# A change to a kernel

A Trainium2 kernel in Tile. Each change is traced through the code before it is run; then its result is given, and at the end why.

## The reference

~~~python
import jax
import jax.numpy as jnp
from jax import lax
import numpy as np
D_MODEL = 1024
BATCH = 1
SEQ = 1024
DEPTH = 1
GRID_W = 64
CTX_LEN = 256
N_HEADS = 8
HEAD_DIM = 64
ATTN_W = N_HEADS * HEAD_DIM
WIN_ROWS_MAX = 8
WIN_COLS = 16
FOURIER_GROUPS = 4
FOURIER_GROUP_DIM = 64
FOURIER_W = FOURIER_GROUPS * FOURIER_GROUP_DIM
CONV_W = 256
CONV_K = 31
N_BRANCHES = 3
NORM_EPS = 1e-6
IN_SIZES = (ATTN_W,) * 4 + (FOURIER_W,) * 2 + (CONV_W,) * 3 + (D_MODEL,) * N_BRANCHES
IN_W = sum(IN_SIZES)
kernel_name = 'hybrid_natten_fourier_conformer_prefix_block'
def rms_norm(x, g):
    xf = x.astype(jnp.float32)
    y = xf * lax.rsqrt(jnp.mean(xf * xf, axis=-1, keepdims=True) + NORM_EPS)
    return (y * g.astype(jnp.float32)).astype(x.dtype)
def layer_norm(x, g, b):
    xf = x.astype(jnp.float32)
    xc = xf - jnp.mean(xf, axis=-1, keepdims=True)
    var = jnp.mean(xc * xc, axis=-1, keepdims=True)
    y = xc * lax.rsqrt(var + NORM_EPS) * g.astype(jnp.float32) + b.astype(jnp.float32)
    return y.astype(x.dtype)
def split_in(p):
    return jnp.split(p, np.cumsum(IN_SIZES)[:-1].tolist(), axis=-1)
def heads(t):
    return t.reshape(t.shape[0], t.shape[1], N_HEADS, HEAD_DIM)
def context_attention(q, k, v):
    s = jnp.einsum('bqhd,bkhd->bhqk', q, k, preferred_element_type=jnp.float32) * (HEAD_DIM ** -0.5)
    p = jax.nn.softmax(s, axis=-1).astype(v.dtype)
    return jnp.einsum('bhqk,bkhd->bqhd', p, v)
def neighbourhood_attention(q, k, v, k_ctx, v_ctx, rpb):
    B, S, H, Dh = q.shape
    rows = S // GRID_W
    kr = min(WIN_ROWS_MAX, rows)
    nw = kr * WIN_COLS
    scale = Dh ** -0.5
    cols = jnp.arange(GRID_W)
    col_start = jnp.clip(cols - WIN_COLS // 2, 0, GRID_W - WIN_COLS)
    key_cols = col_start[:, None] + jnp.arange(WIN_COLS)
    dc_idx = key_cols - cols[:, None] + (WIN_COLS - 1)
    q_rows = jnp.moveaxis(q.reshape(B, rows, GRID_W, H, Dh), 1, 0)
    def one_row(args):
        r, q_r = args
        row_start = jnp.clip(r - kr // 2, 0, rows - kr)
        key_rows = row_start + jnp.arange(kr)
        tok = (key_rows[None, :, None] * GRID_W + key_cols[:, None, :]).reshape(-1)
        k_w = jnp.take(k, tok, axis=1).reshape(B, GRID_W, nw, H, Dh)
        v_w = jnp.take(v, tok, axis=1).reshape(B, GRID_W, nw, H, Dh)
        dr_idx = key_rows - r + (WIN_ROWS_MAX - 1)
        bias = rpb[:, dr_idx[None, :, None], dc_idx[:, None, :]].reshape(H, GRID_W, nw)
        s_win = jnp.einsum('bqhd,bqkhd->bhqk', q_r, k_w, preferred_element_type=jnp.float32) * scale + bias
        s_ctx = jnp.einsum('bqhd,blhd->bhql', q_r, k_ctx, preferred_element_type=jnp.float32) * scale
        p = jax.nn.softmax(jnp.concatenate([s_win, s_ctx], axis=-1), axis=-1).astype(v.dtype)
        return (jnp.einsum('bhqk,bqkhd->bqhd', p[..., :nw], v_w)
                + jnp.einsum('bhql,blhd->bqhd', p[..., nw:], v_ctx))
    out = lax.map(one_row, (jnp.arange(rows), q_rows))
    return jnp.moveaxis(out, 0, 1).reshape(B, S, H, Dh)
def fourier_mix(u):
    B, N, _ = u.shape
    ug = u.astype(jnp.float32).reshape(B, N, FOURIER_GROUPS, FOURIER_GROUP_DIM)
    f = jnp.fft.fftn(ug, axes=(1, 3), norm='ortho').real
    return f.reshape(B, N, FOURIER_W).astype(u.dtype)
def conv_module(c_a, c_b, w_dw, b_dw, ln_g, ln_b, w_pw):
    u = c_a * jax.nn.sigmoid(c_b)
    u = lax.conv_general_dilated(u, w_dw[:, None, :], window_strides=(1,),
                                 padding=[(CONV_K // 2, CONV_K // 2)],
                                 dimension_numbers=('NWC', 'WIO', 'NWC'),
                                 feature_group_count=CONV_W) + b_dw
    u = jax.nn.silu(layer_norm(u, ln_g, ln_b))
    return u @ w_pw
def branch_tail(attn_o, g_a, u_f, g_f, c_a, c_b, g_c, s_a, s_f, s_c,
                w_four, conv_dw, conv_db, ln_g, ln_b, w_pw, p_attn, p_four, p_conv, w_out):
    B, N = attn_o.shape[:2]
    y_a = (attn_o.reshape(B, N, ATTN_W) * jax.nn.silu(g_a)) @ p_attn
    y_f = ((fourier_mix(u_f) @ w_four) * jax.nn.silu(g_f)) @ p_four
    y_c = (conv_module(c_a, c_b, conv_dw, conv_db, ln_g, ln_b, w_pw) * jax.nn.silu(g_c)) @ p_conv
    merged = jax.nn.sigmoid(s_a) * y_a + jax.nn.sigmoid(s_f) * y_f + jax.nn.sigmoid(s_c) * y_c
    return merged @ w_out
def setup_inputs(seed: int = 0) -> dict:
    key = jax.random.key(seed)
    ks = jax.random.split(key, 20)
    def nrm(k, shape, s):
        return jax.random.normal(k, shape, jnp.float32) * s
    return {
        'x': nrm(ks[0], (BATCH, SEQ, D_MODEL), 1.0),
        'c': nrm(ks[1], (BATCH, D_MODEL), 1.0),
        'ctx': nrm(ks[2], (BATCH, CTX_LEN, D_MODEL), 1.0),
        'c_ctx': nrm(ks[3], (D_MODEL,), 1.0),
        'w_mod': nrm(ks[4], (DEPTH, D_MODEL, 3 * D_MODEL), 0.5 * D_MODEL ** -0.5),
        'b_mod': nrm(ks[5], (DEPTH, 3 * D_MODEL), 0.01),
        'g_pre': 1.0 + nrm(ks[6], (DEPTH, D_MODEL), 0.02),
        'g_post': 1.0 + nrm(ks[7], (DEPTH, D_MODEL), 0.02),
        'w_in': nrm(ks[8], (DEPTH, D_MODEL, IN_W), D_MODEL ** -0.5),
        'rpb': nrm(ks[9], (DEPTH, N_HEADS, 2 * WIN_ROWS_MAX - 1, 2 * WIN_COLS - 1), 0.5),
        'w_four': nrm(ks[10], (DEPTH, FOURIER_W, FOURIER_W), FOURIER_W ** -0.5),
        'conv_dw': nrm(ks[11], (DEPTH, CONV_K, CONV_W), CONV_K ** -0.5),
        'conv_db': nrm(ks[12], (DEPTH, CONV_W), 0.01),
        'conv_ln_g': 1.0 + nrm(ks[13], (DEPTH, CONV_W), 0.02),
        'conv_ln_b': nrm(ks[14], (DEPTH, CONV_W), 0.01),
        'w_pw': nrm(ks[15], (DEPTH, CONV_W, CONV_W), CONV_W ** -0.5),
        'p_attn': nrm(ks[16], (DEPTH, ATTN_W, D_MODEL), ATTN_W ** -0.5),
        'p_four': nrm(ks[17], (DEPTH, FOURIER_W, D_MODEL), FOURIER_W ** -0.5),
        'p_conv': nrm(ks[18], (DEPTH, CONV_W, D_MODEL), CONV_W ** -0.5),
        'w_out': nrm(ks[19], (DEPTH, D_MODEL, D_MODEL), D_MODEL ** -0.5),
    }
def reference(x, c, ctx, c_ctx, w_mod, b_mod, g_pre, g_post, w_in, rpb, w_four,
              conv_dw, conv_db, conv_ln_g, conv_ln_b, w_pw, p_attn, p_four, p_conv, w_out):
    sc = jax.nn.silu(c)
    sc_ctx = jax.nn.silu(c_ctx)
    for l in range(DEPTH):
        tail_w = (w_four[l], conv_dw[l], conv_db[l], conv_ln_g[l], conv_ln_b[l], w_pw[l],
                  p_attn[l], p_four[l], p_conv[l], w_out[l])
        shift, scale, gate = jnp.split(sc @ w_mod[l] + b_mod[l], 3, axis=-1)
        shift_c, scale_c, gate_c = jnp.split(sc_ctx @ w_mod[l] + b_mod[l], 3, axis=-1)
        h = rms_norm(x, g_pre[l]) * (1.0 + scale[:, None, :]) + shift[:, None, :]
        hc = rms_norm(ctx, g_pre[l]) * (1.0 + scale_c) + shift_c
        update_ctx = l < DEPTH - 1
        if update_ctx:
            qc, kc, vc, *rest_c = split_in(hc @ w_in[l])
        else:
            kc, vc = jnp.split(hc @ w_in[l][:, ATTN_W:3 * ATTN_W], 2, axis=-1)
        kc, vc = heads(kc), heads(vc)
        q, k, v, *rest = split_in(h @ w_in[l])
        attn = neighbourhood_attention(heads(q), heads(k), heads(v), kc, vc, rpb[l])
        y = branch_tail(attn, *rest, *tail_w)
        x = x + gate[:, None, :] * rms_norm(y, g_post[l])
        if update_ctx:
            attn_c = context_attention(heads(qc), kc, vc)
            yc = branch_tail(attn_c, *rest_c, *tail_w)
            ctx = ctx + gate_c * rms_norm(yc, g_post[l])
    return x
_drawn_inputs = setup_inputs
def setup_inputs(seed=0):
    import zlib
    import numpy as np
    out = dict(_drawn_inputs(seed))
    spreads = {}
    factors = {'b_mod': 5.172,
     'g_pre': 6.523,
     'g_post': 25.982,
     'rpb': 5.323,
     'conv_db': 50.985,
     'conv_ln_g': 39.654,
     'conv_ln_b': 64.0}
    for name, (base, spread) in spreads.items():
        noise = np.random.default_rng([zlib.crc32(name.encode()), seed]).standard_normal(out[name].shape)
        drawn = base * np.exp(spread * noise) if base else spread * noise
        out[name] = jnp.asarray(drawn.astype(out[name].dtype))
    for name, factor in factors.items():
        out[name] = (out[name] * factor).astype(out[name].dtype)
    return out
~~~

## The kernel

This version passes the check below. Parts that the changes do not touch are left out, as marked.

~~~python
import math
from contextlib import ExitStack
import numpy as np
import concourse.bass as bass
import concourse.tile as tile
from concourse import mybir
from concourse._compat import with_exitstack
from concourse.masks import make_identity
F32 = mybir.dt.float32
F32R = mybir.dt.float32r
BF16 = mybir.dt.bfloat16
AF = mybir.ActivationFunctionType
ALU = mybir.AluOpType
PSUM = bass.MemoryType.PSUM
DRAM = bass.MemoryType.DRAM
P = 128
D = 1024
T = 1024
TC = 256
KT = D // P
EPS = 1e-6
NEG = -1.0e30
GW = 64
ROWS = T // GW
# ... lines 25 to 29 left out
Q0, K0, V0, GA0, UF0, GF0, CA0, CB0, GC0, SA0, SF0, SC0 = (
# ... lines 31 to 36 left out
def f32(ap):
    return ap.bitcast(F32)
@with_exitstack
def block_kernel(ctx: ExitStack, tc: tile.TileContext, x, ctxt, cvec, cctx, wmodt, wgate,
                 rows2, cols, w_in, rpbp, w_four, w_pw, pst, w_out, masks, bdc, bds, dcos, dsin, out):
    nc = tc.nc
    pe, act, dve, pool, sp = nc.tensor, nc.scalar, nc.vector, nc.gpsimd, nc.sync
    def after(later, earlier):
        tc.add_manual_dep(later.ins, earlier.ins.name,
                          mybir.DependencyInfo(mybir.DependencyClass.NoSync, mybir.DependencyReason.DATA),
                          reason="issue order")
    def pools(stack, **kw):
# ... lines 49 to 55 stand in the diff
    wp = ctx.enter_context(tc.tile_pool(name="wp", bufs=2))
    hstack = ctx.enter_context(ExitStack())
    hp = pools(hstack, name="hp", bufs=1)
    colt = cst.tile([P, NCOL], F32, name="colt")
    sp.dma_start(colt, cols)
    ident = cst.tile([P, P], F32, name="ident")
    make_identity(nc, ident)
    mhalf = cst.tile([P, 1], F32, name="mhalf")
    pool.memset(mhalf, -0.5)
    ones = cst.tile([P, P], F32, name="ones")
# ... lines 66 to 73 stand in the diff
    held = []
    state = {"raw": 0, "spl": 0}
    def wreq(ap, k, n, parts=1):
        wq.append([ap, k, n, None, None, None, parts])
        return len(wq) - 1
    def emit_raw(i):
        while state["raw"] <= min(i, len(wq) - 1):
            e = wq[state["raw"]]
            t = wp.tile([P, e[1], e[2]], F32, tag="raw", bufs=2, name=f"raw{state['raw']}")
            sp.dma_start(t, e[0])
            e[3] = t
            state["raw"] += 1
    def emit_split(i):
        while state["spl"] <= min(i, len(wq) - 1):
# ... lines 88 to 93 stand in the diff
                ks = slice(i * e[1] // e[6], (i + 1) * e[1] // e[6])
                ops = split(e[3][:, ks], e[4][:, ks], e[5][:, ks])
                for op, prev in zip(ops, held):
                    after(op, prev)
            state["spl"] += 1
    def wget(i):
        emit_split(i)
        emit_raw(i + 1)
        emit_split(i + 1)
        emit_raw(i + 2)
        return wq[i][4], wq[i][5]
    def wcol(c0, parts=1):
        return wreq(w_in[:, c0:c0 + P].rearrange("(k p) c -> p k c", p=P), KT, P, parts)
    def mm3(ps, wh, wl, mh, ml, start, stop, **kw):
        pe.matmul(ps, wh, mh, start=start, stop=False, **kw)
        pe.matmul(ps, wh, ml, start=False, stop=False, **kw)
        pe.matmul(ps, wl, mh, start=False, stop=stop, **kw)
    def tokens_half(pm, wh, wl, half):
        ps = pm.tile([P, 512], F32, tag="m", name="ps")
        s = slice(half * 512, half * 512 + 512)
        for k in range(KT):
            mm3(ps, wh[:, k], wl[:, k], hh[k][:, s], hl[k][:, s], k == 0, k == KT - 1)
            if k % 2 == 1 and k < KT - 1:
                yield None
        yield ps
    def run(gen):
        ps = None
        for v in gen:
            if v is not None:
                ps = v
        return ps
    st = ExitStack()
    stm = ExitStack()
    p0 = pools(stm, name="p0", bufs=1)
    pz = pools(stm, name="pz", bufs=2)
    ps0 = pools(st, name="ps0", bufs=1, space=PSUM)
    pst0 = pools(st, name="pst0", bufs=2, space=PSUM)
    def silu_row(src, tag):
        r = pz.tile([P, D], F32, tag="wmod", name=f"sr_{tag}", bufs=NB)[0:1]
        sp.dma_start(r, src)
# ... lines 134 to 153 left out
        for s, dst in ((0, sv[:, kt:kt + 1]), (1, m)):
# ... lines 155 to 188 left out
        w0[k] = [pz.tile([P, 384], F32R, tag=f"w0{x}", name=f"w0{x}", bufs=3) for x in "hl"]
# ... lines 190 to 196 left out
        act.activation(h32, tp, AF.Identity, scale=av[:, k:k + 1], bias=sv[:, k:k + 1])
# ... lines 198 to 207 left out
    for k in range(KT):
# ... lines 209 to 218 left out
        else:
            for h in range(2):
                if k + 1 < KT:
                    held = h_part(k + 1, h)
                c_part(k, h)
        if k >= LAG:
            after(modulation(k - LAG, xrow, avc, svc)[0], mods[min(k + 1, KT - 1)])
    for k in range(KT - LAG, KT):
        modulation(k, xrow, avc, svc)
    stm.close()
# ... lines 229 to 233 left out
    i_s = [[0, 0, 0] for _ in range(8)]
    i_v, i_kc, i_dft = [[0, 0], [0, 0]], [0] * 4, [[0, 0], [0, 0]]
    i_uf = [wcol(UF0 + c * P, 4) for c in range(2)]
    i_cb1 = wcol(CB0 + P)
    for n in range(2):
        i_v[n] = [wv(n, 0), wv(n, 1)]
        i_kc[2 * n] = wcol(K0 + 2 * n * P)
        i_kc[2 * n + 1] = wcol(K0 + (2 * n + 1) * P)
    for n in range(4):
        i_dft[n // 2][n % 2] = wdft((dcos, dsin)[n % 2], n // 2)
        if n < 3:
            i_s[n][1] = wcol(SF0 + n * P, 2)
    i_gf = [wcol(GF0 + c * P, 2) for c in range(2)]
    i_k, i_q, i_ga = [0] * 4, [0] * 4, [0] * 4
    i_k[0], i_q[0] = wcol(K0), wcol(Q0)
    i_s[3][1] = wcol(SF0 + 3 * P)
    i_gc = [wcol(GC0 + c * P) for c in range(2)]
    i_k[1] = wcol(K0 + P)
    i_p = [0] * 8
    plan = [["q1", "s0", "s1", "s2"], ["k2", "q2", "g0", "s3"], ["k3", "q3", "g1", "s4"],
            ["g2", "s5", "s6", "s7"]]
    for what in sum(plan, []) + ["g3"]:
        n = int(what[1])
        if what[0] == "k":
            i_k[n] = wcol(K0 + n * P)
        elif what[0] == "q":
            i_q[n] = wcol(Q0 + n * P)
        elif what[0] == "g":
# ... lines 262 to 271 stand in the diff
    sb = ExitStack()
    cva = pools(sb, name="cva", bufs=1, side="right")
    gt = pools(sb, name="gt", bufs=2, side="right")
    su = ExitStack()
    cv = pools(su, name="cv", bufs=1, side="right")
    u = [cv.tile([P, T + CONV_K - 1], F32, name=f"u{c}") for c in range(2)]
    cacc = [cva.tile([P, T], F32, name=f"cacc{c}") for c in range(2)]
    for c in range(2):
        pool.memset(u[c][:, 0:PADL], 0.0)
        pool.memset(u[c][:, PADL + T:], 0.0)
    def glu(c, h, ca, cb):
        th = gt.tile([P, 512], F32, tag="gth", name="th")
        act.activation(th, cb, AF.Tanh, scale=0.5)
        s = slice(PADL + h * 512, PADL + h * 512 + 512)
        dve.scalar_tensor_tensor(out=u[c][:, s], in0=th, scalar=1.0, in1=ca, op0=ALU.add, op1=ALU.mult)
    dwt = cst.tile([P, 2 * CONV_K], F32, name="dwt")
    dve.tensor_scalar(out=dwt, in0=colt[:, COL_DW:COL_DW + 2 * CONV_K], scalar1=0.5, scalar2=None, op0=ALU.mult)
    def conv_gen(c):
        for k in range(CONV_K):
            w = dwt[:, c * CONV_K + k:c * CONV_K + k + 1]
            if k == 0:
                dve.tensor_scalar(out=cacc[c], in0=u[c][:, 0:T], scalar1=w,
                                  scalar2=colt[:, COL_DB + c:COL_DB + c + 1], op0=ALU.mult, op1=ALU.add)
            else:
                tc.keep_in_program_order(dve.scalar_tensor_tensor(
                    out=cacc[c], in0=u[c][:, k:k + T], scalar=w, in1=cacc[c], op0=ALU.mult, op1=ALU.add))
            yield
# ... lines 299 to 301 left out
    for h in range(2):
        act.copy(ca1[h], c_ps[1][h])
    st.close()
    def conv_all():
        for c in range(2):
            yield from conv_gen(c)
    conv = conv_all()
    def taps(n):
        for _ in range(n):
            next(conv, None)
    man = ctx.enter_context(ExitStack())
    man.enter_context(tc.manual_schedule(engines={mybir.EngineType.PE}))
    emit_split(0)
    held = []
# ... lines 316 to 322 left out
    yf = [hcp.tile([P, T], F32, name=f"yf{m}") for m in range(2)]
# ... lines 324 to 327 left out
    pm = pools(bs, name="pmb", bufs=6, space=PSUM)
# ... lines 329 to 333 left out
    def gate_tile(wi, pmx, tmp, pre, post):
        wh, wl = wget(wi)
        for h in range(2):
            for ps in tokens_half(pmx, wh, wl, h):
                if ps is None:
                    yield
            th = tmp.tile([P, 512], F32, tag="gth", name="th")
            act.activation(th, ps, AF.Tanh, scale=0.5)
            dve.scalar_tensor_tensor(out=th, in0=th, scalar=1.0, in1=ps, op0=ALU.add, op1=ALU.mult)
            s = slice(h * 512, h * 512 + 512)
            pool.tensor_tensor(out=post(s), in0=pre(s), in1=th, op=ALU.mult)
            yield
    def col_tile(wi, use):
        wh, wl = wget(wi)
# ... lines 348 to 352 left out
    def value_part(ch, wi, tiles):
        wh, wl = wget(i_v[ch][wi])
# ... lines 355 to 372 left out
    def context_keys(p):
        wh, wl = wget(i_kc[p])
        ps = pm.tile([P, 256], F32, tag="m", name="ps")
# ... lines 376 to 381 left out
    def dft_part(ch, i, eo):
        wh, wl = wget(i_dft[ch][i])
        eo.append(pm.tile([P, 2, 256], F32, tag="m", name="eo"))
        for m in range(2):
            ms = slice(m * P, (m + 1) * P)
            for k in range(4):
                mm3(eo[i][:, m], ae[i][0][:, k, ms], ae[i][1][:, k, ms], wh[:, k], wl[:, k], k == 0, k == 3)
            yield
        if i == 0:
            return
        for m in range(2):
# ... lines 393 to 397 left out
            dve.tensor_tensor(out=yf[m][:, b:b + 256], in0=es, in1=pso, op=ALU.subtract)
            if ch == 0:
                dve.tensor_tensor(out=yf[m][:, T - 1:T - 256:-1], in0=es[:, 1:], in1=pso[:, 1:], op=ALU.add)
            else:
                dve.tensor_tensor(out=yf[m][:, T - 256:T - 512:-1], in0=es, in1=pso, op=ALU.add)
                pool.tensor_copy(yf[m][:, 512:513], edge[m][:, 1:2])
    def put_th(row):
        def use(h, v):
            th = gt.tile([P, 512], F32, tag="gth", name="th")
            act.activation(th, v, AF.Tanh, scale=0.5)
            sp.dma_start(thd[row][:, h * 512:h * 512 + 512], th)
        return use
    hb2 = {}
    def main_b():
        for c in range(2):
            yield from col_tile(i_uf[c], lambda h, v: act.copy(uts[c][:, h * 512:h * 512 + 512], v))
        yield from col_tile(i_cb1, lambda h, v: glu(1, h, ca1[h], v))
        for ch in range(2):
            tiles = [pm.tile([P, 2, 256], F32, tag="m", name="ps") for _ in range(5)]
            for wi in range(2):
                yield from value_part(ch, wi, tiles)
            for p in range(2):
                yield from context_keys(2 * ch + p)
        for n in range(4):
            if n % 2 == 0:
                eo = []
            yield from dft_part(n // 2, n % 2, eo)
            if n < 3:
# ... lines 426 to 432 stand in the diff
        for _ in range(n):
            next(main, None)
            tap["acc"] += tap["rate"]
            while tap["acc"] >= 1.0:
                tap["acc"] -= 1.0
                taps(1)
    cxs = ExitStack()
    cx = pools(cxs, name="cx", bufs=1)
    cz = pools(cxs, name="cz", bufs=2)
    cts = [normed(ctxt, i, cx, cz, "junk") for i in range(2)]
    adv(8)
    for k in range(KT):
# ... lines 445 to 449 left out
        act.activation(h32, tp, AF.Identity, scale=avc[:, k:k + 1], bias=svc[:, k:k + 1])
        split(h32, ch_[k], cl_[k])
    cxs.close()
    tap["rate"] = 0.7
    fs_ = ExitStack()
    bp = pools(fs_, name="bp", bufs=1)
    b2 = pools(fs_, name="b2", bufs=2)
    hb2["p"] = b2
    def half_load(src, shape, tag, bp, b2, rtag=None):
        r = b2.tile(shape, F32, tag=rtag or f"cr{tag}", name=f"r_{tag}", bufs=2 if rtag else 1)
        sp.dma_start(r, src)
        hi = bp.tile(shape, F32R, name=f"h_{tag}")
        lo = bp.tile(shape, F32R, name=f"l_{tag}")
        split(r, hi, lo)
        return hi, lo
    wfh, wfl = half_load(w_four.rearrange("(k p) c -> p k c", p=P), [P, 2, 256], "wf", bp, b2)
# ... lines 466 to 468 left out
    def fold(c):
# ... lines 470 to 472 left out
        rev = ut[:, T - 1:512:-1]
        dve.tensor_tensor(out=e32[:, 1:], in0=ut[:, 1:512], in1=rev, op=ALU.add)
# ... lines 475 to 483 left out
    def fold_alt(c):
# ... lines 485 to 490 left out
        ah, al = bp.tile([P, 2], F32R, name=f"ah{c}"), bp.tile([P, 2], F32R, name=f"al{c}")
# ... lines 492 to 508 left out
    for si, (f, nm) in enumerate(((ef, "a"), (of, "b"))):
# ... lines 510 to 523 left out
        ps = pt_.tile([P, 2], F32, tag="t", name="ps")
# ... lines 525 to 532 left out
    for _ in main:
# ... lines 534 to 542 left out
    at = ExitStack()
# ... lines 544 to 548 left out
    pm = pools(at, name="pmc", bufs=2, space=PSUM)
# ... lines 550 to 555 left out
    def k_tile(p):
        kst = a1.tile([P, 2, T], F32R, tag="kst", name="kst", bufs=2)
        wh, wl = wget(i_k[p])
        for h in range(2):
            for v in tokens_half(pm, wh, wl, h):
                if v is not None:
                    put_k(kst, v, slice(h * 512, h * 512 + 512))
                yield
        kv[p] = [kst, [], None]
    def q_tile(p):
        wh, wl = wget(i_q[p])
        for h in range(2):
            qd = a1.tile([P, 2, 2, 4, P], F32R, tag="qd", name="qd", bufs=3)
            for v in tokens_half(pm, wh, wl, h):
                if v is None:
                    yield
                    continue
                for h_, (a, b) in enumerate(((0, 64), (64, 0))):
                    src = v[a:a + 64].rearrange("p (r j c) -> p j r c", r=8, j=4)
                    def dst(q0, hl_):
                        return qd[q0:q0 + 64, hl_, h_, :, ::-1].rearrange("p j (r c) -> p j r c", r=8)
                    act.copy(dst(a, 0), src)
                    act.copy(dst(b, 0), src)
                    dve.tensor_tensor(out=dst(a, 1), in0=src, in1=f32(dst(a, 0)), op=ALU.subtract)
                    dve.tensor_tensor(out=dst(b, 1), in0=src, in1=f32(dst(a, 0)), op=ALU.subtract)
                yield
            kv[p][1].append(qd)
        vc = a1.tile([P, 2, 256], F32R, tag="vc", name="vc", bufs=2)
        sp.dma_start(f32(vc), vd[T:T + TC, p * 256:(p + 1) * 256].rearrange("(b p) e -> p b e", p=P))
        kv[p][2] = vc
    lx = ExitStack()
    bp = pools(lx, name="bp2", bufs=1)
    b2 = pools(lx, name="b4", bufs=2)
    def main_l():
        yield from k_tile(0)
        yield from q_tile(0)
# ... lines 592 to 598 stand in the diff
    tap["rate"] = 0.0
    adv(2)
    pwh, pwl = half_load(w_pw.rearrange("(k p) c -> p k c", p=P), [P, 2, 256], "pw", bp, b2, "lnq")
    o32_ = bp.tile([P, P], F32, name="o32_")
    pool.memset(o32_, 1.0 / 256.0)
    omat = bp.tile([P, P], F32R, name="omat")
    act.copy(omat, o32_)
    yc = [bp.tile([P, T], F32, name=f"yc{m}") for m in range(2)]
    vs8 = bp.tile([P, 8], F32, name="vs8")
    halves = [slice(h * 512, h * 512 + 512) for h in range(2)]
    def split_ln(src):
        hi = b2.tile([P, 512], F32R, tag="lnh", name="hi", bufs=4)
        lo = b2.tile([P, 512], F32R, tag="lnl", name="lo", bufs=4)
        split(src, hi, lo)
# ... lines 613 to 615 left out
    for h, s in enumerate(halves):
# ... lines 617 to 621 left out
        for c in range(2):
            dve.tensor_tensor(out=cacc[c][:, s], in0=cacc[c][:, s], in1=mean, op=ALU.subtract)
            t = b2.tile([P, 512], F32, tag="lnq", name="t")
            act.activation(t, cacc[c][:, s], AF.Square)
            sqs[h].append(split_ln(t))
    for h in range(2):
        adv(4)
        pv_ = psc.tile([P, 4, 2], F32, tag="sc", name="pv_")
        for t in range(4):
            ts_ = slice(t * P, (t + 1) * P)
# ... lines 632 to 634 left out
        dve.tensor_scalar(out=vs8[:, 4 * h:4 * h + 4], in0=pv_[:, :, 0], scalar1=EPS, scalar2=None, op0=ALU.add)
    rs8 = bp.tile([P, 8], F32, name="rs8")
    pool.tensor_tensor(out=rs8, in0=vs8, in1=mhalf[:, 0:1].to_broadcast([P, 8]), op=ALU.pow)
    sp.dma_start(rsd.rearrange("o (t p) -> p (o t)", p=P), rs8)
    rsb = bp.tile([P, T], F32, name="rsb")
    sp.dma_start(rsb, dap(rsd[0:1, 0:1], 0, [[0, P], [1, T]]))
    adv(7)
    zz = []
    for h, s in enumerate(halves):
        zz.append([])
        for c in range(2):
            z = cacc[c][:, s]
            dve.tensor_tensor(out=z, in0=z, in1=rsb[:, s], op=ALU.mult)
            th = b2.tile([P, 512], F32, tag="lnt", name="th")
            act.activation(th, z, AF.Tanh, scale=hb[:, c:c + 1], bias=hb[:, 2 + c:3 + c])
            dve.tensor_scalar(out=z, in0=z, scalar1=colt[:, COL_LG + c:COL_LG + c + 1],
                              scalar2=colt[:, COL_LB + c:COL_LB + c + 1], op0=ALU.mult, op1=ALU.add)
            dve.scalar_tensor_tensor(out=z, in0=th, scalar=1.0, in1=z, op0=ALU.add, op1=ALU.mult)
            zz[h].append(split_ln(z))
    for h, s in enumerate(halves):
        adv(4)
        for m in range(2):
            ms = slice(m * P, (m + 1) * P)
            ps = psw.tile([P, 512], F32, tag="sw", name="ps")
            for c in range(2):
                mm3(ps, pwh[:, c, ms], pwl[:, c, ms], *zz[h][c], c == 0, c == 1)
            act.activation(yc[m][:, s], ps, AF.Copy, scale=0.5)
    for _ in main:
        pass
    lx.close()
# ... lines 665 to 671 stand in the diff
        for h in range(2):
            for v in tokens_half(pm, wh, wl, h):
                if v is not None:
                    th = a2.tile([P, 512], F32, tag="gth", name="th")
                    act.activation(th, v, AF.Tanh, scale=0.5)
# ... lines 677 to 683 stand in the diff
        for h_ in range(2):
            for ty, dc in ((0, 0), (1, -8)):
                t = a1.tile([P, 12, 32], F32, tag="braw", name="braw", bufs=5)
                dr = 0 if a == 0 else -4
                off = (2 * p + h_) * RPB_ROWS * RPB_PITCH + (RPB_R0 + dr) * RPB_PITCH + dc
                sp.dma_start(t.rearrange("p a b -> p (a b)"),
                             dap(rpbp, off, [[RPB_PITCH, 8], [1, 16], [1, 384]]))
                raws[(p, a, h_, ty)] = t
    live = {}
    def scores(p, a, j, h_):
# ... lines 694 to 696 left out
        r0 = 4 * a
        if h_ == 0:
            vt = a2.tile([P, 3, 256], F32R, tag="vt", name="vt", bufs=2)
            for g in range(3):
                sp.dma_start(f32(vt[0:4 * W, g]),
                             dap(vd[0:1, 0:1], ((r0 + 4 * g) * GW + C) * D + p * 256,
                                 [[GW * D, 4], [D, W], [1, 256]]))
            live["vt", p, a, j] = vt
            live["sc"] = psc.tile([P, 2, 256], F32, tag="sc", name="pcs")
        pcs = live["sc"][:, h_]
        bias = a2.tile([P, 12, W], F32, tag="bias", name="bias")
        m_ = a * 3 + MJ[j]
        pool.tensor_tensor(out=bias, in0=raws[(p, a, h_, 0 if j == 0 else 1)][:, :, 0:W],
                           in1=mk[:, m_, 0:n].rearrange("p (r w) -> p r w", w=W), op=ALU.add)
        pw_ = psw.tile([P, n], F32, tag="sw", name="pw_")
        mov = kst[:, h_].rearrange("p (r c) -> p r c", c=GW)[:, r0:r0 + 12, C:C + W]
# ... lines 713 to 718 left out
        mx = a2.tile([P, 2], F32, tag="mx", name="mx", bufs=3)
        dve.tensor_reduce(out=mx[:, 0:1], in_=pcs, axis=mybir.AxisListType.X, op=ALU.max)
        sb_ = a2.tile([P, n], F32, tag="sb", name="sb_")
        dve.tensor_tensor_reduce(out=sb_, in0=pw_, in1=bias.rearrange("p r w -> p (r w)"), scale=1.0,
                                 scalar=mx[:, 0:1], op0=ALU.add, op1=ALU.max, accum_out=mx[:, 1:2])
        nm = a2.tile([P, 1], F32, tag="nm", name="nm", bufs=3)
# ... lines 725 to 734 left out
    def turn(p, a, j, h_):
        W = WJ[j]
        n, kw = 12 * W, 4 * W
        pr = live.pop(("pr", p, a, j, h_))
        tp = ppt.tile([P, 8, P], F32, tag="tp", name="tp")
        for b in range(5):
            src = pr[:, b * kw:(b + 1) * kw] if b < 3 else pr[:, n + (b - 3) * P:n + (b - 2) * P]
            pe.transpose(tp[0:(kw if b < 3 else P), b], src, ident)
        pt = a2.tile([P, 5, 2, P], F32R, tag="pt", name="pt")
        for (q, b0, b1) in (((P, 0, 5),) if W == 32 else ((kw, 0, 3), (P, 3, 5))):
            act.copy(pt[0:q, b0:b1, 0], tp[0:q, b0:b1])
            dve.tensor_tensor(out=pt[0:q, b0:b1, 1], in0=tp[0:q, b0:b1], in1=f32(pt[0:q, b0:b1, 0]),
                              op=ALU.subtract)
        live["pt", p, a, j, h_] = pt
    def weighted(p, a, j, h_):
        vc = kv[p][2]
        kw = 4 * WJ[j]
        vt, pt = live["vt", p, a, j], live.pop(("pt", p, a, j, h_))
        if h_ == 0:
            live["pv"] = ppv.tile([P, 2, 2, P], F32, tag="pv", name="pv")
            live["t"] = (a2.tile([P, 256], F32, tag="pvs", name="s_"), a2.tile([P, 256], F32, tag="pvt", name="t_"))
        o = live["pv"][:, h_].rearrange("p a b -> p (a b)")
# ... lines 757 to 760 left out
        s_, t_ = live["t"]
        lo_, hi_ = ((64, 0), (0, 64))[h_]
        act.copy(s_[hi_:hi_ + 64], o[lo_:lo_ + 64])
        dve.tensor_tensor(out=t_[hi_:hi_ + 64], in0=o[hi_:hi_ + 64], in1=s_[hi_:hi_ + 64], op=ALU.add)
        if h_ == 0:
            return
        dst = attn[p].rearrange("p (r c) -> p r c", c=GW)[:, 8 * a:8 * a + 8, 16 * j:16 * j + 16]
        pool.tensor_tensor(out=dst, in0=t_[:, 0:P][:, ::-1].rearrange("p (r c) -> p r c", c=16),
                           in1=t_[:, P:2 * P][:, ::-1].rearrange("p (r c) -> p r c", c=16), op=ALU.add)
    bias_base(0, 0)
    def fill_pair(p):
        for what in plan[p]:
            yield from FILL[what[0]](int(what[1]))
    units = [(p, a, j, h_) for p in range(4) for a in range(2) for j in range(4) for h_ in range(2)]
    cur, left = iter(()), 0
    for i, (p, a, j, h_) in enumerate(units):
        n = i % 16
        if n == 0:
# ... lines 779 to 784 stand in the diff
                bias_base(*nx)
        share = -(-left // (16 - n))
        left -= share
        def fill(m):
            for _ in range(m):
                next(cur, None)
        scores(p, a, j, h_)
# ... lines 792 to 797 left out
    for _ in cur:
        pass
    last = ga_tile(3)
    next(last)
    weighted(*units[-2])
    turn(*units[-1])
    for _ in range(3):
        next(last)
    weighted(*units[-1])
    for _ in last:
# ... lines 808 to 869 stand in the diff
    for k in range(KT):
        wh, wl = wget(i_o1[k // 2])
        for t in range(8):
            ts_ = slice(t * P, (t + 1) * P)
            mm3(p1[t], mh[k][:, ts_], ml[k][:, ts_], wh[:, k % 2], wl[:, k % 2], k == 0, k == KT - 1)
        r = o2.tile([P, 512], F32, tag="wor", name="r")
        sp.dma_start(r, w_out[k * P:(k + 1) * P, 512:1024])
        split(r, woh[:, k], wol[:, k], dve)
    csil = cst.tile([P, KT], F32, name="csil")
    cth = cst.tile([P, KT], F32, name="cth")
    act.activation(cth, colt[:, COL_C:COL_C + KT], AF.Tanh, scale=0.5)
    dve.scalar_tensor_tensor(out=csil, in0=cth, scalar=1.0, in1=colt[:, COL_C:COL_C + KT], op0=ALU.add, op1=ALU.mult)
    gacc = op.tile([P, D], F32, name="gacc")
    for k in range(KT):
        gw = o2.tile([P, D], F32, tag="xo", name="gw")
        sp.dma_start(gw, wgate[k * P:(k + 1) * P, :])
        if k == 0:
            dve.tensor_scalar(out=gacc, in0=gw, scalar1=csil[:, 0:1], scalar2=None, op0=ALU.mult)
        else:
            dve.scalar_tensor_tensor(out=gacc, in0=gw, scalar=csil[:, k:k + 1], in1=gacc, op0=ALU.mult, op1=ALU.add)
    grow = []
    for i in range(2):
        t = o2.tile([P, D], F32, tag="xo", name="grow")
        sp.dma_start(t, dap(rows2, i * D, [[0, P], [1, D]]))
        grow.append(t)
    ggb = op.tile([P, D], F32, name="ggb")
    ys, s1 = [], []
    for t in range(8):
        y = op.tile([P, 512], F32, name=f"y{t}")
        dve.tensor_copy(y, p1[t])
# ... lines 900 to 902 left out
        ys.append(y)
        s1.append(ss)
    for h in range(2):
        s = slice(h * 512, h * 512 + 512)
        ps = pso.tile([P, 512], F32, name=f"po{6 + h}")
        pe.matmul(ps, ones, gacc[:, s], start=True, stop=True)
        dve.scalar_tensor_tensor(out=ggb[:, s], in0=ps, scalar=0.5, in1=grow[0][:, s], op0=ALU.mult, op1=ALU.add)
        pool.tensor_tensor(out=ggb[:, s], in0=ggb[:, s], in1=grow[1][:, s], op=ALU.mult)
    for t in range(8):
        pool.tensor_tensor(out=ys[t], in0=ys[t], in1=ggb[:, 0:512], op=ALU.mult)
    for t in range(8):
        ts_ = slice(t * P, (t + 1) * P)
        xt = o2.tile([P, D], F32, tag="xo", name="xt")
        sp.dma_start(xt, x[ts_, :])
        ps = pso.tile([P, 512], F32, name=f"po{t}")
        for k in range(KT):
            mm3(ps, mh[k][:, ts_], ml[k][:, ts_], woh[:, k], wol[:, k], k == 0, k == KT - 1)
        sq = o2.tile([P, 512], F32, tag="osq", name="sq")
        act.activation(sq, ps, AF.Square, accum_out=s1[t][:, 1:2])
        v = o2.tile([P, 1], F32, tag="ov", name="v")
        dve.tensor_tensor(out=v, in0=s1[t][:, 0:1], in1=s1[t][:, 1:2], op=ALU.add)
        dve.tensor_scalar(out=v, in0=v, scalar1=1.0 / D, scalar2=16.0 * EPS, op0=ALU.mult, op1=ALU.add)
        rs = o2.tile([P, 1], F32, tag="or", name="rs")
        pool.tensor_tensor(out=rs, in0=v, in1=mhalf, op=ALU.pow)
        yg = o2.tile([P, 512], F32, tag="yg", name="yg")
        dve.tensor_tensor(out=yg, in0=ps, in1=ggb[:, 512:], op=ALU.mult)
        o = o2.tile([P, D], F32, tag="oo", name="o")
        for h, src in ((0, ys[t]), (1, yg)):
            s = slice(h * 512, h * 512 + 512)
            dve.scalar_tensor_tensor(out=o[:, s], in0=src, scalar=rs, in1=xt[:, s], op0=ALU.mult, op1=ALU.add)
# ... lines 933 to 938 stand in the diff
        for jt, (j, W, C) in enumerate(((0, 24, 0), (1, 32, 8), (3, 24, 40))):
            v = m[:, a * 3 + jt, :12 * W].reshape(8, 16, 12, W)
            for r in range(8):
                rs = min(max(8 * a + r - 4, 0), ROWS - 8) - 4 * a
                for c in range(16):
                    cs = min(max(16 * j + c - 8, 0), GW - 16) - C
                    v[7 - r, 15 - c, rs:rs + 8, cs:cs + 16] = 0.0
    return m
def _constants():
# ... lines 948 to 952 left out
    for i in range(2):
        s = slice(64 * i, 64 * i + 64)
        bc[s, s], bs[s, s] = np.cos(pd) / 256.0, np.sin(pd) / 256.0
    return [a.astype(np.float32) for a in (bc, bs, np.cos(ph), np.sin(ph))]
def kernel(**inputs):
    import concourse.bacc as bacc
    from concourse.bass_utils import run_bass_kernel_spmd
    g = {k: np.asarray(v) for k, v in inputs.items()}
    def col(v, n):
        return v.reshape(n, P).T
# ... lines 963 to 967 left out
    arrays = {
        "x": g["x"][0], "ctx": g["ctx"][0], "c": g["c"], "c_ctx": g["c_ctx"][None],
        "wmodt": wm[:, :2 * D].T, "wgate": wm[:, 2 * D:],
        "rows2": np.stack([bm[2 * D:], g["g_post"][0]])[None],
        "cols": np.concatenate([col(bm[:D], 8), col(bm[D:2 * D], 8), col(g["g_pre"][0], 8), col(g["c"][0], 8),
                                col(g["conv_db"][0], 2), col(g["conv_ln_g"][0], 2), col(g["conv_ln_b"][0], 2),
                                dw[:, :P].T, dw[:, P:].T], axis=1),
# ... lines 975 to 980 left out
    for name, a in arrays.items():
        a = np.ascontiguousarray(a)
        feed[f"in_{name}_dram"] = a
        aps.append(nc.dram_tensor(f"in_{name}_dram", a.shape, mybir.dt.from_np(a.dtype), kind="ExternalInput").ap())
# ... lines 985 to 989 left out
~~~

## The check

Each version is built for the chip and then run in the instruction-level simulator with its race detector on. The run must end, and the outputs must be finite and agree with the reference within bounds. A version can fail by a data race, a semaphore race, a deadlock, NaN or inf, wrong values, a read of memory that it has not written, or a refusal by the build. The simulator fills memory that was never written with NaN and refuses most reads of bytes that still belong to an earlier tile. Tile gives a tile its slot at its first write; tiles of one tag take their slots in the order in which the code first writes them, while other ready work may be reordered; a deadlock over slots is found when the kernel is built.

## Change 1, to the kernel above

~~~diff
--- before.py
+++ after.py
@@ -49,7 +49,7 @@
         return stack.enter_context(tc.tile_pool(reuse_waits="tile", **kw))
     dpool = ctx.enter_context(tc.tile_pool(name="dpool", bufs=1, space=DRAM))
     vd = dpool.tile([T + TC, D], F32, name="vd")
-    fcd = dpool.tile([4, P, T], F32, name="fcd")
+    fcd = dpool.tile([8, P, T], F32, name="fcd")
     thd = dpool.tile([16, P, T], F32, name="thd")
     rsd = dpool.tile([1, T], F32, name="rsd")
     cst = ctx.enter_context(tc.tile_pool(name="cst", bufs=1))
@@ -66,8 +66,8 @@
     pool.memset(ones, 1.0)
     hb = cst.tile([P, 4], F32, name="hb")
     dve.tensor_scalar(out=hb, in0=colt[:, COL_LG:COL_LG + 4], scalar1=0.5, scalar2=None, op0=ALU.mult)
-    hh = [hp.tile([P, T], F32R, name=f"hh{k}") for k in range(KT)]
-    hl = [hp.tile([P, T], F32R, name=f"hl{k}") for k in range(KT)]
+    hh = [hp.tile([P, T], F32R, tag=f"hh{k}", name=f"hh{k}") for k in range(KT)]
+    hl = [hp.tile([P, T], F32R, tag=f"hl{k}", name=f"hl{k}") for k in range(KT)]
     def split(src, hi, lo, lo_eng=None):
         return act.copy(hi, src), (lo_eng or pool).tensor_tensor(out=lo, in0=src, in1=f32(hi), op=ALU.subtract)
     wq = []
@@ -88,6 +88,9 @@
             j = state["spl"]
             emit_raw(j)
             e = wq[j]
+            if e[6] == 0:
+                state["spl"] += 1
+                continue
             e[4] = wp.tile([P, e[1], e[2]], F32R, tag="whi", name=f"whi{j}")
             e[5] = wp.tile([P, e[1], e[2]], F32R, tag="wlo", name=f"wlo{j}")
             for i in range(e[6]):
@@ -262,10 +265,11 @@
             i_ga[n] = wcol(GA0 + n * P)
         else:
             i_s[n][2] = wcol(SC0 + n * P)
+    pairs = []
+    i_f = [wcol(SF0 + d * P) for d in (4, 5)]
+    for b, d in [(1, 6)] + [(0, d) for d in range(0, 8, 2)]:
+        pairs.append((b, d, [wcol((SA0, SF0)[b] + (d + i) * P, 0) for i in range(2)]))
     for d in range(8):
-        i_s[d][0] = wcol(SA0 + d * P)
-        if d > 3:
-            i_s[d][1] = wcol(SF0 + d * P)
         i_p[d] = wreq(pst[:, d * P:(d + 1) * P].rearrange("(k p) c -> p k c", p=P), KT, P)
     i_o1 = [wreq(w_out[kk * 256:(kk + 1) * 256, 0:512].rearrange("(k p) c -> p k c", p=P), 2, 512)
             for kk in range(4)]
@@ -426,7 +430,7 @@
                 yield from col_tile(i_s[n][1], put_th(8 + n))
         for m in range(2):
             yield from gate_tile(i_gf[m], pm, gt, lambda s: yf[m][:, s], lambda s: yf[m][:, s])
-            sp.dma_start(fcd[m], yf[m])
+            sp.dma_start(fcd[4 + m], yf[m])
     main = main_b()
     tap = {"rate": 0.0, "acc": 0.0}
     def adv(n):
@@ -592,7 +596,7 @@
         yield from col_tile(i_s[3][1], put_th(11))
         for m in range(2):
             yield from gate_tile(i_gc[m], pm, gt, lambda s: yc[m][:, s], lambda s: yc[m][:, s])
-            sp.dma_start(fcd[2 + m], yc[m])
+            sp.dma_start(fcd[6 + m], yc[m])
         yield from k_tile(1)
     pt_ = psw
     main = main_l()
@@ -665,7 +669,7 @@
     sb.close()
     ao_stack = ExitStack()
     aop = pools(ao_stack, name="aop", bufs=1, side="right")
-    attn = [aop.tile([P, T], F32, name=f"attn{p}") for p in range(4)]
+    attn = [aop.tile([P, T], F32, tag="attn", name="attn0", bufs=2)]
     a2 = pools(at, name="a2", bufs=2)
     def s_tile(d):
         wh, wl = wget(i_s[d][2])
@@ -677,7 +681,8 @@
                     sp.dma_start(thd[d][:, h * 512:h * 512 + 512], th)
                 yield
     def ga_tile(p):
-        return gate_tile(i_ga[p], pm, a2, lambda s: attn[p][:, s], lambda s: attn[p][:, s])
+        yield from gate_tile(i_ga[p], pm, a2, lambda s: attn[p][:, s], lambda s: attn[p][:, s])
+        sp.dma_start(fcd[p], attn[p])
     FILL = {"k": k_tile, "q": q_tile, "s": s_tile, "g": ga_tile}
     raws = {}
     def bias_base(p, a):
@@ -779,6 +784,8 @@
             for _ in cur:
                 pass
             cur, left = fill_pair(p), 8 * len(plan[p])
+            if p > 0:
+                attn.append(aop.tile([P, T], F32, tag="attn", name=f"attn{p}", bufs=2))
         if j == 0 and h_ == 0:
             nx = (p, 1) if a == 0 else (p + 1, 0)
             if nx[0] < 4:
@@ -808,62 +815,200 @@
         pass
     at.close()
     fx.close()
+    ao_stack.close()
+    ms_ = ExitStack()
+    mp = pools(ms_, name="mp", bufs=1, side="right")
+    mg = [mp.tile([P, T], F32, name=f"mg{d}") for d in range(8)]
     ds = ExitStack()
     gp = pools(ds, name="gp", bufs=1)
-    d2 = pools(ds, name="d2", bufs=2)
-    ms_ = ExitStack()
-    gh = [gp.tile([P, T], F32R, name=f"gh{k}") for k in range(KT)]
-    gl = [gp.tile([P, T], F32R, name=f"gl{k}") for k in range(KT)]
-    for k in range(4):
-        split(attn[k], gh[k], gl[k], dve)
-    ao_stack.close()
-    mp = pools(ms_, name="mp", bufs=1, side="right")
-    mg = [mp.tile([P, T], F32, name=f"mg{d}") for d in range(8)]
-    for k in range(4):
-        for h in range(2):
-            s = slice(h * 512, h * 512 + 512)
-            t = d2.tile([P, 512], F32, tag="fc", name="t", bufs=4)
+    d2 = pools(ds, name="d2", bufs=10)
+    pm = pools(ds, name="pmd", bufs=8, space=PSUM)
+    def tmp(name):
+        return d2.tile([P, 512], F32, tag="tmp", name=name)
+    def slot(i, name):
+        return gp.tile([P, T], F32R, tag=f"g{i}", name=name)
+    H = (slice(0, 512), slice(512, 1024))
+    tsum = {n: [slot(4 * i + j, f"t{n}{j}") for j in range(4)] for i, n in enumerate((2, 3, 4))}
+    bop = {(1, 1): [(hh[k][:, H[0]], hl[k][:, H[0]]) for k in range(4)],
+           (2, 1): [(hh[4 + k][:, H[0]], hl[4 + k][:, H[0]]) for k in range(4)],
+           (2, 2): [(hh[4 + k][:, H[1]], hl[4 + k][:, H[1]]) for k in range(4)],
+           1: [(hh[k][:, H[1]], hl[k][:, H[1]]) for k in range(4)]}
+    for n in (2, 3, 4):
+        bop[n] = [(tsum[n][k // 2][:, H[k % 2]], tsum[n][2 + k // 2][:, H[k % 2]]) for k in range(4)]
+    def h_sums():
+        t1s = []
+        for k in range(4):
+            (b11, l11), (b12, l12), (b21, l21), (b22, l22) = (
+                [f32(v) for v in bop[i][k]] for i in ((1, 1), 1, (2, 1), (2, 2)))
+            t1, t2, t3 = tmp("t1"), tmp("t2"), tmp("t3")
+            for eng, t, steps in ((dve, t1, ((b12, b11, ALU.subtract), (t1, l12, ALU.add), (t1, l11, ALU.subtract))),
+                                  (pool, t3, ((b22, b12, ALU.subtract), (t3, l22, ALU.add), (t3, l12, ALU.subtract))),
+                                  (dve, t2, ((b22, t1, ALU.subtract), (t2, l22, ALU.add)))):
+                for i0, i1, o in steps:
+                    eng.tensor_tensor(out=t, in0=i0, in1=i1, op=o)
+            t1s.append(t1)
+            for n, t in ((2, t2), (3, t3)):
+                split(t, *bop[n][k], dve)
+            pool.tensor_tensor(out=t2, in0=b21, in1=t2, op=ALU.subtract)
+            pool.tensor_tensor(out=t2, in0=t2, in1=l21, op=ALU.add)
+            split(t2, *bop[4][k], dve)
+        return t1s
+    ops = {}
+    def wtile(nm):
+        return [wp.tile([P, KT, P], F32R, tag=t, name=nm) for t in ("whi", "wlo")]
+    def prep0(n):
+        idx = pairs[n][2]
+        emit_raw(idx[0])
+        r = wq[idx[0]][3]
+        c0 = wtile(f"c0{n}")
+        for j in range(2):
+            dst = [v[:, 4 * j:4 * j + 4] for v in c0]
+            split(r[:, 4 * j:4 * j + 4], *dst, dve)
+            ops[n, ("a11", "a12")[j]] = dst
+    def prep(n):
+        b, d, idx = pairs[n]
+        emit_raw(idx[1])
+        r0, r1 = wq[idx[0]][3], wq[idx[1]][3]
+        a11, a12, a21, a22 = r0[:, 0:4], r0[:, 4:8], r1[:, 0:4], r1[:, 4:8]
+        def put(name, src, hl_, j):
+            dst = [v[:, 4 * j:4 * j + 4] for v in hl_]
+            split(src, *dst, dve)
+            ops[n, name] = dst
+        if n > 0:
+            prep0(n)
+        s = [tmp(f"s{i}").rearrange("p (k c) -> p k c", k=4) for i in range(4)]
+        pool.tensor_tensor(out=s[0], in0=a21, in1=a22, op=ALU.add)
+        pool.tensor_tensor(out=s[1], in0=s[0], in1=a11, op=ALU.subtract)
+        c1 = [slot(12 + i, f"c1{n}").rearrange("p (k c) -> p k c", k=8) for i in range(2)]
+        c3 = slot(14, f"c3{n}").rearrange("p (h k c) -> p h k c", h=2, k=4)
+        put("s1", s[0], c1, 0)
+        put("s2", s[1], c1, 1)
+        pool.tensor_tensor(out=s[2], in0=a11, in1=a21, op=ALU.subtract)
+        pool.tensor_tensor(out=s[3], in0=a12, in1=s[1], op=ALU.subtract)
+        c2 = wtile(f"c2{n}")
+        put("s3", s[2], c2, 0)
+        put("s4", s[3], c2, 1)
+        split(a22, c3[:, 0], c3[:, 1], dve)
+        ops[n, "a22"] = [c3[:, 0], c3[:, 1]]
+        emit_raw(idx[1] + 2)
+    def product(ps, n, a, b, start):
+        ah, al = ops[n, a]
+        for k in range(4):
+            mm3(ps, ah[:, k], al[:, k], *bop[b][k], start and k == 0, k == 3, skip_group_check=True)
+    def bank(name):
+        return pm.tile([P, 512], F32, tag="m", name=name)
+    def snap(ps, eng, name):
+        t = tmp(name)
+        if eng is act:
+            act.copy(t, ps)
+        else:
+            dve.tensor_copy(t, ps)
+        return t
+    def emit_th(row, h, src):
+        th = tmp("th")
+        act.activation(th, src, AF.Tanh, scale=0.5)
+        sp.dma_start(row[:, H[h]], th)
+    def emit_gate(n, i, h, src):
+        b, d, _ = pairs[n]
+        s = H[h]
+        if b == 0:
+            act.activation(mg[d + i][:, s], src, AF.Tanh, scale=0.5)
+        else:
+            emit_th(thd[8 + d + i], h, src)
+    def add(eng, a, b, name):
+        t = tmp(name)
+        eng.tensor_tensor(out=t, in0=a, in1=b, op=ALU.add)
+        return t
+    px = {}
+    def step(n, what):
+        if what == "p1":
+            px[n, "x"] = bank("x")
+            product(px[n, "x"], n, "a11", (1, 1), True)
+            px[n, "s1"] = snap(px[n, "x"], act, "s1")
+        elif what == "p2":
+            y = bank("y")
+            product(y, n, "a12", (2, 1), True)
+            emit_gate(n, 0, 0, add(dve, px[n, "s1"], y, "c11"))
+        elif what == "p5":
+            px[n, "z"] = bank("z")
+            product(px[n, "z"], n, "s1", 1, True)
+            px[n, "s5"] = snap(px[n, "z"], act, "s5")
+        elif what == "p6":
+            product(px[n, "x"], n, "s2", 2, False)
+            px[n, "s2"] = snap(px[n, "x"], dve, "u2")
+        elif what == "p7":
+            product(px[n, "x"], n, "s3", 3, False)
+            u3 = snap(px[n, "x"], dve, "u3")
+            emit_gate(n, 1, 1, add(pool, u3, px[n, "s5"], "c22"))
+        elif what == "p3":
+            product(px[n, "z"], n, "s4", (2, 2), False)
+            emit_gate(n, 0, 1, add(dve, px[n, "s2"], px[n, "z"], "c12"))
+        elif what == "p3z":
+            px[n, "y3"] = bank("y3")
+            product(px[n, "y3"], n, "s4", (2, 2), True)
+        elif what == "p3e":
+            v = add(pool, px[n, "s2"], px[n, "s5"], "u4")
+            emit_gate(n, 0, 1, add(dve, v, px[n, "y3"], "c12"))
+        elif what == "p4":
+            product(px[n, "x"], n, "a22", 4, False)
+            emit_gate(n, 1, 0, px[n, "x"])
+    wf = [wget(w) for w in i_f]
+    prep0(0)
+    t1s = h_sums()
+    for h in (1, 0):
+        for i in range(2):
+            emit_th(thd[12 + i], h, run(tokens_half(pm, *wf[i], h)))
+        if h:
+            for k in range(4):
+                split(t1s[k], *bop[1][k], dve)
+    prep(0)
+    NP = len(pairs)
+    for n in range(NP):
+        if n == 0:
+            seq = ("p1", "p2", "p3z", "p5", "p6", "p7", "p3e", "p4")
+        else:
+            seq = ("p1", "p2", "p6", "p5", "p7", "p3", "p4")
+        for i, w in enumerate(seq):
+            step(n, w)
+            if i == 3 and n + 1 < NP:
+                prep(n + 1)
+    order = [0, 1, 2, 3, 4, 5, 6, 7, 8, 9, 10, 11, 12, 13, 14, 15]
+    gh, gl = [], []
+    for k in range(8):
+        gh.append(slot(order[2 * k], f"gh{k}"))
+        gl.append(slot(order[2 * k + 1], f"gl{k}"))
+        for s in H:
+            t = tmp("gin")
             sp.dma_start(t, fcd[k][:, s])
-            split(t, gh[4 + k][:, s], gl[4 + k][:, s], dve)
-    pm = pools(ds, name="pmd", bufs=8, space=PSUM)
-    ths = {}
-    def gates(d):
-        for b in range(3):
-            live = b == 0 or (b == 1 and d > 3)
-            if live:
-                wh, wl = wget(i_s[d][b])
-            for h in range(2):
-                s = slice(h * 512, h * 512 + 512)
-                th = mg[d][:, s] if b == 0 else d2.tile([P, 512], F32, tag=f"th{b}{h}", name="th", bufs=1)
-                if live:
-                    act.activation(th, run(tokens_half(pm, wh, wl, h)), AF.Tanh, scale=0.5)
-                else:
-                    sp.dma_start(th, thd[d + 8 * (b == 1)][:, s])
-                ths[d, b, h] = th
+            split(t, gh[k][:, s], gl[k][:, s], dve)
+    mh = [hp.tile([P, T], F32R, tag=f"hh{k}", name=f"mh{k}") for k in range(KT)]
+    ml = [hp.tile([P, T], F32R, tag=f"hl{k}", name=f"ml{k}") for k in range(KT)]
     def project(d):
         wh, wl = wget(i_p[d])
+        th = {}
         for h in range(2):
-            s = slice(h * 512, h * 512 + 512)
+            for b in (1, 2):
+                th[b, h] = tmp("th")
+                sp.dma_start(th[b, h], thd[d + 8 * (b == 1)][:, H[h]])
+        for h in range(2):
+            s = H[h]
+            th[0, h] = mg[d][:, s]
             for b, (k0, k1) in enumerate(((0, 4), (4, 6), (6, 8))):
-                ps = pm.tile([P, 512], F32, tag="m", name="ps")
+                ps = bank("ps")
                 for k in range(k0, k1):
                     mm3(ps, wh[:, k], wl[:, k], gh[k][:, s], gl[k][:, s], k == k0, k == k1 - 1)
-                th = ths[d, b, h]
-                dve.scalar_tensor_tensor(out=th, in0=th, scalar=1.0, in1=ps, op0=ALU.add, op1=ALU.mult)
+                t = th[b, h]
+                dve.scalar_tensor_tensor(out=t, in0=t, scalar=1.0, in1=ps, op0=ALU.add, op1=ALU.mult)
                 if b > 0:
-                    pool.tensor_tensor(out=mg[d][:, s], in0=mg[d][:, s], in1=th, op=ALU.add)
+                    pool.tensor_tensor(out=mg[d][:, s], in0=mg[d][:, s], in1=t, op=ALU.add)
+            split(mg[d][:, s], mh[d][:, s], ml[d][:, s], dve)
     for d in range(8):
-        gates(d)
         project(d)
     ds.close()
-    hstack.close()
     fs = ExitStack()
     op = pools(fs, name="op", bufs=1)
     o2 = pools(fs, name="o2", bufs=2)
     pso = pools(fs, name="pso", bufs=1, space=PSUM)
-    mh = [op.tile([P, T], F32R, name=f"mh{k}") for k in range(KT)]
-    ml = [op.tile([P, T], F32R, name=f"ml{k}") for k in range(KT)]
-    held = [split(mg[k], mh[k], ml[k], dve)[0] for k in range(KT)][6:7]
     p1 = [pso.tile([P, 512], F32, name=f"po{t}") for t in range(8)]
     woh = op.tile([P, KT, 512], F32R, name="woh")
     wol = op.tile([P, KT, 512], F32R, name="wol")
@@ -933,6 +1078,7 @@
             sp.dma_start(out[ts_, s], o[:, s])
     fs.close()
     ms_.close()
+    hstack.close()
 def _masks():
     m = np.full((P, 6, 384), NEG, np.float32)
     for a in range(2):
~~~

### Trace

1. Hunks in order.
- `fcd` grows from 4 to 8 DRAM rows.
- `hh`/`hl` get tags `hh{k}`/`hl{k}` in `hp` (bufs=1).
- `emit_split` skips requests with `parts == 0`.
- Request order: `i_f` (SF 4, 5), five `pairs` with parts 0, then `i_p`, `i_o1`.
- `yf` goes to `fcd[4+m]`, `yc` to `fcd[6+m]`.
- `attn` becomes tag "attn", bufs=2; `ga_tile` stores `attn[p]` to `fcd[p]`; tiles are appended at `p > 0`.
- Tail: `mg` earlier, `gp` tags g0..g15, `d2` tag "tmp" bufs=10, PSUM `pmd` tag "m" bufs=8, a seven-product scheme, `gh`/`gl` from `fcd`, `mh`/`ml` on the `hh`/`hl` tags, the `held` line removed.
- `hstack.close()` moves to the end.

2. Do two `attn` slots suffice? `plan` runs g0 in pair 1, g1 in pair 2, g2 first in pair 3, g3 last. `attn2` is first written by `weighted` in pair 2 and needs attn0's release, the `fcd[0]` store. `for _ in cur: pass` at i=32 exhausts pair 1's fills, so that store precedes. attn3 at i=48 follows g1's store likewise. Trailing `weighted` calls lag about two units; g0 is third in its plan, and g2's first gate product comes after three yields. The pipeline lines 792 to 797 are left out, and the plan is unchanged. `ga_tile` as a generator yields the same count, and `for _ in last` reaches its DMA.

3. `fcd` rows: 0-3 attention, 4-5 `yf`, 6-7 `yc`. `project` uses k ranges (0,4), (4,6), (6,8), which match. `thd`: 8-10 and 11 as before, 12-13 from `i_f`, 14-15 from pair (1,6) through `thd[8+d+i]`. All 16 rows have writers before `project` reads them.

4. Algebra. In `bop`, key 1 first names B12. t1 = B12−B11, t2 = B22−t1, t3 = B22−B12, T4 = B21−t2. S1 = a21+a22, S2 = S1−a11, S3 = a11−a21, S4 = a12−S2.
- c11 = P1+P2.
- x = P1+P6 gives u2; adding P7 gives u3; c22 = u3+P5.
- c12 = u2+P5+P3.
- c21 = u3+a22·(B21−t2), the standard U3−P4.
`emit_gate(n,i,h)` indices: c11 (0,0), c12 (0,1), c21 (1,0), c22 (1,1). These agree with the definitions.

5. B12 is overwritten by `split(t1s[k], *bop[1][k])` after both h=1 `tokens_half` runs. The h=0 runs read only `H[0]`. Later products use (1,1), (2,1), (2,2) and key 1 as T1; nothing wants the old B12.

6. PSUM accumulation after a read. x, y, z, y3 are separate tiles, each a full bank. The Trainium skill, PSUM page, states that `last_mm` leaves the written bits set and that `first_mm` clears only its own bank, so `start=False` on x adds. Tile orders each `snap` against the next product on that bank. At most four tiles per pair are live against 8 slots. Each `add` has one PSUM input on dve; the pool adds take `tmp` tiles only (u3, s5, s2).

7. "raw" slots, bufs=2. Let f0, f1 be the indices of `i_f`, so pair 0 has idx f1+1 and f1+2. `wget(f1)` calls `emit_split(f1+1)`, which is skipped, and then `emit_raw(f1+2)`. That DMA needs the slot of raw f1 (f1+1 takes f0's slot), and it is released by f1's split. In `prep(n)`, `emit_raw(idx[1]+2)` follows all readers of r0 and r1. This tag resolves provided those splits run.

8. "whi"/"wlo" slots. `wtile` passes no `bufs`, so `wp`'s 2 holds. First-write order: f0, f1, c00, c20, c01, c21, and so on. `wf = [wget(w) for w in i_f]` holds both slots. `prep0(0)` then writes c00, which needs f0's slot. f0 is read by `tokens_half(pm, *wf[0], h)` for h=1 and then h=0. The question is whether those matmuls depend on anything behind c00's split.

9. Data dependences of f0's readers:
- h=1, i=0 reads the original `hh`/`hl`.
- h=0, i=0 reads `H[0]`, which is never rewritten.
- Their PSUM banks come from 8 slots, and only four are taken here.
`man.enter_context(tc.manual_schedule(engines={PE}))` concerns PE only. The PE order is f0h1, f1h1, f0h0, f1h0, and none of these needs an ACT or DVE result. f0 releases after the third, so c00's `act.copy` can run. Other ready ACT work may pass it, and the PE stream has no wait on that work anyway.

10. "tmp" slots, 10, in first-write order. For each k the order is t1, t3, t2. t1 is held until `split(t1s[k])`, after the h=1 runs. t2 and t3 release through splits into `tsum` (g0..g11, fresh slots). The peak is four t1 plus transients. The two h=1 `th` tiles release by DMA. The t1 splits wait on the h=1 matmuls and on the steps of `h_sums()` that write t1 or read B12. No cycle appears here.

11. Steady state for whi. c20 (`prep(0)`) takes f1's slot after f1h0.
- n=0: `prep(1)` comes after p5. c01 needs c00, whose readers p1 and p2 are done. c21 needs c20, read by p3z (done) and p7 (coded later).
- PE's p6 and p7 need s2, s3, and the snap u2 before p7. u2 is a `tmp` first written in the code after `prep(1)`'s s0..s3. Those four are first written by pool from raws or from an earlier one of the four, and otherwise need slots only. Live then: s1, s5, c11 and th transient, four s, u2, which is at most 9. c21's split writes whi, not tmp, so u2 may pass it.
- c11 on g12/g13 needs p5 (done) and p6 (s2 of pair 0, not blocked).
- c31 on g14 needs p4 of pair 0.

12. Does p4 stall on tmp? s0 and s1 release after p6; s2 and s3 release after p7. p7 needs u2 only. u3, c22, th, u4 and c12 follow as slots free, and p4 needs only the u3 snap. Live before u3: s1 is gone after c11, leaving s5, u2 and at most four s, so slots remain.

For n≥1, `prep(n+1)` follows p5 with p6 done. c2 waits for p7 and p3; u3, c22 and c12 fit beside s5, u2, s2, s3. `emit_raw(idx[1]+2)` waits on the a22 split, hence on p4 of the earlier pair; the `thd` stores there are n=0 only and SP may reorder them. For n=4, `idx[1]+2` loads `i_p[0]` and `i_p[1]`.

13. `gh`/`gl` reuse g0..g14 after the last products; g15 is new. `mh[d]` reuses `hh{d}` after pair 4. `wget(i_p[0])` skips the parts-0 entries, whose raws are already emitted. whi for `i_p[0]` follows c04 and `i_p[1]` follows c24. `held` remains `[]` or as set in left-out lines.

14. SBUF in KiB per partition. Tail: hp 64, gp 16×4 = 64, mg 32, d2 20, wp 8+8+8 = 24, total 204, plus `cst`. The limit is about 208 KiB. Base is 208896 B, leaving about 3900 B. `cst` holds ident 512, ones 512, dwt 248, colt 100×4 = 400, and mhalf, hb, csil, cth at 32 each when padded; about 1810 B. The total is about 210700 B, which fits. Other persistent tiles in left-out lines are not shown. For comparison, the old tail had hp 64, gp 64, mg 32, wp 24, d2 8+8, total 200.

Final phase: hp 64 replaces op's `mh`/`ml` 64, so the sum is unchanged. Pool order: `hstack` closes last, `ds` and `fs` nest above it, and `ms_` is on the right side.

15. Precision. All sums are fp32 before the hi/lo split, and the scheme amplifies rounding only slightly. The t1 sums include the lo terms.

16. Weighing. No certain fault was found. The riskiest new access is c00 taking f0's whi slot, closed because `tokens_half(pm, *wf[i], h)` depends on nothing behind it. The residual risks, in order, are SBUF headroom of about 2 KiB, then a slot deadlock at build. The forecast is a pass.

Verdict before the run: it passes the check (chance of passing: 62 in 100).

### Result

The version passed the check.

## Why change 1 passed

A near version gave wrong values:

~~~text
output 0 (1, 1024, 1024): relative error 2.981e-02 (under 2e-2 is asked for); farthest at (0, 814, 903): 5.125117778778076 for 9.156912803649902
~~~

From that version to this one (the hunks that bear on the fault; 5 others are left out):

~~~diff
--- before.py
+++ after.py
@@ -846,10 +847,23 @@
                 for i0, i1, o in steps:
                     eng.tensor_tensor(out=t, in0=i0, in1=i1, op=o)
-            for n, t in ((1, t1), (2, t2), (3, t3)):
+            t1s.append(t1)
+            for n, t in ((2, t2), (3, t3)):
                 split(t, *bop[n][k], dve)
             pool.tensor_tensor(out=t2, in0=b21, in1=t2, op=ALU.subtract)
             pool.tensor_tensor(out=t2, in0=t2, in1=l21, op=ALU.add)
             split(t2, *bop[4][k], dve)
+        return t1s
     ops = {}
+    def wtile(nm):
+        return [wp.tile([P, KT, P], F32R, tag=t, name=nm) for t in ("whi", "wlo")]
+    def prep0(n):
+        idx = pairs[n][2]
+        emit_raw(idx[0])
+        r = wq[idx[0]][3]
+        c0 = wtile(f"c0{n}")
+        for j in range(2):
+            dst = [v[:, 4 * j:4 * j + 4] for v in c0]
+            split(r[:, 4 * j:4 * j + 4], *dst, dve)
+            ops[n, ("a11", "a12")[j]] = dst
     def prep(n):
         b, d, idx = pairs[n]
@@ -942,9 +953,13 @@
             product(px[n, "x"], n, "a22", 4, False)
             emit_gate(n, 1, 0, px[n, "x"])
-    h_sums()
-    for i, w in enumerate(i_f):
-        wh, wl = wget(w)
-        for h in range(2):
-            emit_th(thd[12 + i], h, run(tokens_half(pm, wh, wl, h)))
+    wf = [wget(w) for w in i_f]
+    prep0(0)
+    t1s = h_sums()
+    for h in (1, 0):
+        for i in range(2):
+            emit_th(thd[12 + i], h, run(tokens_half(pm, *wf[i], h)))
+        if h:
+            for k in range(4):
+                split(t1s[k], *bop[1][k], dve)
     prep(0)
     NP = len(pairs)
~~~

The place most open to breaking is the in-place operand `1: [(hh[k][:, H[1]], hl[k][:, H[1]]) for k in range(4)]`. These bytes first hold B12, which is k 0 to 3 of the normalised input for tokens 512 to 1023. They later hold T1 = B12−B11. The two `i_f` tiles are still computed by `tokens_half`, which needs the original values.

The rule comes from the code: a read coded after a write to the same tile gets the new value. Such a read is ordered, so it gives wrong values and no race.

The near version ran `h_sums()` first, with `for n, t in ((1, t1), (2, t2), (3, t3)): split(t, *bop[n][k], dve)`. Its h=1 runs then contracted T1 in place of B12 for four of eight k. That corrupts the second half of `thd[12]` and `thd[13]`, the Fourier gates of `mg[4]` and `mg[5]`. The message names no tile, but it fits. The values are finite, token 814 lies in 512 to 1023, and `w_out` spreads the error to every column, 903 included. Only two gate tiles over half the tokens are hit, likely why the error is 2.981e-02.

This version keeps t1 in `t1s`, runs `for h in (1, 0)`, and issues `split(t1s[k], *bop[1][k], dve)` under `if h:`, after both h=1 runs. A chip run: not run.

The trace in hindsight. The forecast was right. Step 5 decided it: B12 is overwritten only after both h=1 runs. Step 16 ranked c00's slot as riskiest; the near run points to the B12 overwrite.

Step 9 is false in "none of these needs an ACT or DVE result". The `wf` high parts come from `act.copy` in `split`. Those copies are coded before c00's, so the conclusion stands.

Step 14's "about 1810 B" recounts to 512+512+256+416+128 = 1824 B, with dwt and colt padded too.

Steps 2 and 14 rested on left-out lines: the attention pipeline and other `cst` tiles. The build settles both open doubts: SBUF fits and there is no slot deadlock.

To carry over. When a change writes a derived operand over part of a tile that other code still reads, list every reader of the old value and check that each is coded before the overwrite. Tile orders the accesses as written, so a late reader gets finite wrong values and no race report.
